# A change to a kernel

A Trainium2 kernel in Tile for eight cores. Each change is traced through the code before it is run; then its result is given, and at the end why.

## The inputs

From the reference program:

~~~python
D_MODEL = 1024
BATCH = 1
SEQ = 1024
DEPTH = 2
CHUNK = 64
SSD_HEADS = 16
SSD_HEAD_DIM = 64
SSD_INNER = SSD_HEADS * SSD_HEAD_DIM
SSD_GROUPS = 2
SSD_STATE = 128
SSD_CONV = 4
SSD_CHUNK = CHUNK
SSD_CONV_DIM = SSD_INNER + 2 * SSD_GROUPS * SSD_STATE
SGU_BLOCK = 128
SGU_GROUPS = 8
SGU_WIDTH = 1024
SGU_GROUP_DIM = SGU_WIDTH // SGU_GROUPS
EVEN_IN = SSD_INNER + SSD_CONV_DIM + SSD_HEADS + 2 * SGU_WIDTH
EVEN_MIX = SSD_INNER + SGU_WIDTH
DIFF_HEADS = 8
DIFF_HEAD_DIM = 64
DIFF_V_DIM = 2 * DIFF_HEAD_DIM
DIFF_QK = DIFF_HEADS * 2 * DIFF_HEAD_DIM
Q_BLOCK = 128
D_FF = 4 * D_MODEL
DEEPNORM_ALPHA = (2 * DEPTH) ** 0.25
DEEPNORM_BETA = (8 * DEPTH) ** -0.25
N_EVEN = (DEPTH + 1) // 2
N_ODD = DEPTH // 2
LN_EPS = 1e-5
kernel_name = 'hybrid_ssd_sgu_diffattn_deepnorm'
~~~

The reference program's inputs, by name, type and shape, before any split over the cores:

~~~text
x: bfloat16 [1, 1024, 1024]
even_w_in: bfloat16 [1, 1024, 4624]
even_conv_w: bfloat16 [1, 4, 1536]
even_conv_b: bfloat16 [1, 1536]
even_dt_bias: bfloat16 [1, 16]
even_a_log: bfloat16 [1, 16]
even_d: bfloat16 [1, 16]
even_ssd_norm_w: bfloat16 [1, 1024]
even_sgu_ln_g: bfloat16 [1, 1024]
even_sgu_ln_b: bfloat16 [1, 1024]
even_sgu_w: bfloat16 [1, 8, 128, 128]
even_sgu_b: bfloat16 [1, 8, 128]
even_w_out: bfloat16 [1, 2048, 1024]
odd_w_qkv: bfloat16 [1, 1024, 3072]
odd_lambda_q1: bfloat16 [1, 64]
odd_lambda_k1: bfloat16 [1, 64]
odd_lambda_q2: bfloat16 [1, 64]
odd_lambda_k2: bfloat16 [1, 64]
odd_subln_w: bfloat16 [1, 128]
odd_w_out: bfloat16 [1, 1024, 1024]
ln_mix_g: bfloat16 [2, 1024]
ln_mix_b: bfloat16 [2, 1024]
ln_ffn_g: bfloat16 [2, 1024]
ln_ffn_b: bfloat16 [2, 1024]
mlp_w_up: bfloat16 [2, 1024, 4096]
mlp_w_down: bfloat16 [2, 4096, 1024]
~~~

## The kernel

This version passes the check below. Parts that the changes do not touch are left out, as marked.

~~~python
import contextlib
import math
import ml_dtypes
import numpy as np
import concourse.bass as bass
import concourse.tile as tile
from concourse import mybir
from concourse.libnrt import (
    PhysicalAddress,
    get_dma_mask_from_physical,
    logical_to_physical_core_id,
)
BF = mybir.dt.bfloat16
F32 = mybir.dt.float32
ALU = mybir.AluOpType
ACT = mybir.ActivationFunctionType
AX = mybir.AxisListType
GROUPS = [list(range(8))]
P = 128
ALPHA = 4.0 ** 0.25
EPS = 1e-5
LAM_INIT = 0.8 - 0.6 * math.exp(-0.3)
def input_shard_spec():
    r = ("core_a", "core_b", "hbm")
    return {
        "even_dt_bias": (None, r),
        "even_a_log": (None, r),
        "even_d": (None, r),
        "mlp_w_up": (None, None, "hbm"),
        "mlp_w_down": (None, "hbm", None),
    }
def chip_cores(arm):
    me = arm.logical % 8
    base = arm.logical - me
    return me, [logical_to_physical_core_id(base + q, arm.node_id_4, trn_type="TRN2") for q in range(8)]
def engines_of(mask, n):
    m, got = 0, 0
    for e in range(16):
        if mask >> e & 1 and got < n:
            m |= 1 << e
            got += 1
    return m
def send_to(cc, sem, phys, mask, src, dst):
    pa = PhysicalAddress.from_phys(phys)
    return bass.RemoteDMATransfer(
        dma_engine_mask=mask, srcs=[src], dsts=[bass.Dst(dst, rid=pa.rid, pnc=pa.pnc, write_sem=sem.sem)]
    )
def alltoall_send(tc, cc, moves):
    for arm in tc.SwitchCoreId([mybir.EngineType.Pool], n=128):
        me, phys = chip_cores(arm)
        for sem, dst, src in moves:
            far = [q for q in range(8) if get_dma_mask_from_physical(phys[me], phys[q]) != 0xFFFF]
            taken, ts = 0, []
            for q in far + [q for q in range(8) if q not in far]:
                m = engines_of(get_dma_mask_from_physical(phys[me], phys[q]) & ~taken, 2)
                taken |= m
                ts.append(send_to(cc, sem, phys[q], m, src[:, q, :], dst[:, me, :]))
            cc.remote_dma_fused(ts)
    def wait():
        for sem, dst, _ in moves:
            cc.wait_inc(sem, 16, acquire=[dst])
    return wait
def alltoall(tc, cc, moves):
    alltoall_send(tc, cc, moves)()
def swap_pair(tc, cc, moves):
    for arm in tc.SwitchCoreId([mybir.EngineType.Pool], n=128):
        me, phys = chip_cores(arm)
        for sem, dst, src in moves:
            cc.remote_dma_fused([send_to(cc, sem, phys[me ^ 1], 0xFFFF, src, dst)])
    for sem, dst, _ in moves:
        cc.wait_inc(sem, 16, acquire=[dst])
def gather_first(tc, moves):
    every = [d for ds, _ in moves for d in ds]
    with tc.collective(replica_groups=GROUPS, shared_outs=every, sems=2 * len(moves)) as cc:
        for arm in tc.SwitchCoreId([mybir.EngineType.Pool], n=128):
            me, phys = chip_cores(arm)
            for i, (dsts, src) in enumerate(moves):
                m = get_dma_mask_from_physical(phys[me], phys[0])
                cc.remote_dma_fused([send_to(cc, cc.sems[2 * i + me // 4], phys[0], m, src, dsts[me])])
        for arm in tc.SwitchCoreId([mybir.EngineType.Pool], n=128):
            me, phys = chip_cores(arm)
            if me == 0:
                for i, (dsts, _) in enumerate(moves):
                    for g in range(2):
                        ranks = range(4 * g, 4 * g + 4)
                        n = sum(bin(get_dma_mask_from_physical(phys[q], phys[0])).count("1") for q in ranks)
                        cc.wait_inc(cc.sems[2 * i + g], n, acquire=[dsts[q] for q in ranks])
def bc(ap, pos, n):
    a = ap.unsqueeze(pos)
    s = list(a.shape)
    s[pos] = n
    return a.broadcast_to(s)
def kernel(tc, ins, outs):
    nc = tc.nc
# ... lines 95 to 99 left out
    w_out1 = ins["odd_w_out"][0]
    pid = nc.partition_id()
    g4 = pid // 4
    i = np.arange(128)
    cst = np.zeros((128, 4, 128), np.float32)
    cst[:, 0] = np.eye(128)
    cst[:, 1] = (i[:, None] <= i[None, :])
    cst[:, 2] = (i[:, None] > i[None, :])
    cst[:, 3] = 1.0
    cst_d = nc.inline_tensor(cst.astype(ml_dtypes.bfloat16), "cst_tab")
# ... lines 110 to 117 left out
    for h in range(8):
        d = i[None, :] - i[:, None]
        corr[h] = np.where(d > 0, -2.0 * slopes[h] * d, 0.0)
        corr[h][(i[None, :] // 64) > (i[:, None] // 64)] = -1e30
    corr_d = nc.inline_tensor(corr.astype(ml_dtypes.bfloat16), "corr_tab")
    with (
        tc.sbuf_pool(name="const", bufs=1) as cp,
        tc.sbuf_pool(name="wts", bufs=9) as wp1,
        tc.sbuf_pool(name="work", bufs=1) as sp,
        tc.sbuf_pool(name="tmp", bufs=2) as tp,
        tc.psum_pool(name="psA0", bufs=2) as pa0,
        contextlib.ExitStack() as late,
    ):
        def s2(name):
            return sp.tile([P, 8, 128], BF, name=name, tag="s2", bufs=10)
        ssd_scope = contextlib.ExitStack()
        ssp = ssd_scope.enter_context(tc.sbuf_pool(name="ssd", bufs=1))
        def load(dst, src, eng=None):
            return (eng or nc.sync).dma_start(out=dst, in_=src)
        y_rcv = sp.tile([P, 8, 128], BF, name="y_rcv")
        cc_y = contextlib.ExitStack()
        cy = cc_y.enter_context(tc.collective(replica_groups=GROUPS, sems=1, shared_outs=[y_rcv[:]]))
        pcnt = [0]
        def psA(dt=F32):
            pcnt[0] += 1
            pool = pools[pcnt[0] % len(pools)]
            return pool.tile([P, 512] if dt == F32 else [P, 1024], dt, name="psA", tag="psA")
        pbs = contextlib.ExitStack()
        pa1 = pbs.enter_context(tc.psum_pool(name="psA1", bufs=2))
        pb = pbs.enter_context(tc.psum_pool(name="psB", bufs=2))
        pools = [pa0, pa1]
        def narrow():
            pbs.close()
            pn = pbs.enter_context(tc.psum_pool(name="psN", bufs=6, reuse_waits="tile"))
            pools[:] = [pa0, pn, pn, pn]
        def psB():
            return pb.tile([P, 1024], F32, name="psB", tag="psB")
        mhalf = cp.tile([P, 1], F32, name="mhalf")
        nc.vector.memset(mhalf[:], -0.5)
        epsb = cp.tile([P, 1], F32, name="epsb")
        nc.vector.memset(epsb[:], EPS)
        last = [None]
        def mm(*a, **k):
            last[0] = nc.tensor.matmul(*a, **k)
            return last[0]
        def tr(*a, **k):
            last[0] = nc.tensor.transpose(*a, **k)
            return last[0]
        def keep_warm(n, ps=None):
            ps = ps or psA()
            order = mybir.DependencyInfo(mybir.DependencyClass.NoSync, mybir.DependencyReason.SCHED_ONLY)
            for _ in range(n):
                prev = last[0] and last[0].ins.name
                mm(ps[:], lhsT=ident, rhs=consts[:].rearrange("p a b -> p (a b)"), start=True, stop=True)
                if prev:
                    tc.add_manual_dep(last[0].ins, prev, order, reason="keep PE warm")
        def rsqrt_act(out, v, scale=1.0):
            nc.scalar.activation(out, v, ACT.Ln, bias=epsb[:], scale=scale)
            nc.scalar.activation(out, out, ACT.Exp, scale=-0.5)
        def rsqrt(v):
            nc.gpsimd.tensor_tensor(out=v, in0=v, in1=mhalf[:].broadcast_to(list(v.shape)), op=ALU.pow)
        nc.scalar.preload_act_table_set("natural_log_exp_and_others")
        consts = cp.tile([P, 4, 128], BF, name="consts")
        nc.sync.dma_start(out=consts[:], in_=cst_d[:])
        ident, tri, low, ones = (consts[:, j, :] for j in range(4))
        x_sb = [ssp.tile([P, 1024], BF, name="x_sb", tag="x_sb", bufs=4) for _ in range(8)]
        wssd = ssp.tile([P, 8, 514], BF, name="wssd", tag="wssd")
# ... lines 185 to 195 left out
        hp = cp.tile([P, 3, 2], BF, name="hp")
# ... lines 197 to 199 left out
        prm = cp.tile([P, 128], BF, name="prm")
# ... lines 201 to 206 left out
        prm2 = cp.tile([P, 128], BF, name="prm2")
        nc.gpsimd.memset(prm2[:], 0.0)
        for j, nme in enumerate(("ln_mix_g", "ln_mix_b", "ln_ffn_g", "ln_ffn_b")):
            nc.gpsimd.dma_start(
                out=prm2[16 * j : 16 * j + 16, :], in_=ins[nme][:, :].rearrange("l (j p) -> (l j) p", p=P)
            )
        nc.gpsimd.dma_start(out=prm2[64:72, :], in_=ins["even_ssd_norm_w"][0].rearrange("(j p) -> j p", p=P))
        nc.gpsimd.dma_start(out=prm2[72:73, :], in_=ins["odd_subln_w"][:, :])
        lams = cp.tile([P, 4, 64], BF, name="lams")
        for j, nme in enumerate(("q1", "k1", "q2", "k2")):
            nc.gpsimd.dma_start(out=lams[:, j, :], in_=ins[f"odd_lambda_{nme}"][0].partition_broadcast(P))
        def rowbc(ap, n, name):
            tl = cp.tile([P, n], BF, name=name)
            nc.sync.dma_start(out=tl[:], in_=ap.partition_broadcast(P))
            return tl
        def cols(w, c0):
            return w.rearrange("(k p) n -> p k n", p=P)[:, :, c0 : c0 + 512]
        def rows(w, r0):
            return w[r0 : r0 + 512, :].rearrange("(k p) n -> p k n", p=P)
        U0 = 2576
        queue = [(f"u{j}", cols(w_in, U0 + 512 * j)) for j in (2, 3, 0, 1)]
        queue += [(f"wo0_{r}", rows(w_out0, 512 * r)) for r in (2, 3, 0, 1)]
        def queue_mlp(l):
            for q in range(4):
                queue.append((f"up{l}_{q}", cols(ins["mlp_w_up"][l], 512 * q)))
            for q in range(4):
                queue.append((f"dn{l}_{q}", rows(ins["mlp_w_down"][l], 512 * q)))
        queue_mlp(0)
        for nme, c0 in (("k", 1024), ("q", 0), ("v", 2048)):
            for q in range(2):
                queue.append((f"{nme}{q}", cols(w_qkv, c0 + 512 * q)))
        queue += [(f"wo1_{r}", rows(w_out1, 512 * r)) for r in range(2)]
        queue_mlp(1)
        W, wpool = {}, {}
        def feed(pool, gate=None):
            if not queue:
                return
            nme, src = queue.pop(0)
            tl = pool.tile(list(src.shape), BF, name="wchunk", tag="wchunk")
            W[nme], wpool[nme] = tl, pool
            if gate is not None:
                nc.gpsimd.tensor_copy(out=tl[0:1, 0, 0:1], in_=gate)
            load(tl[:], src)
        def done(nme, gate=None):
            feed(wpool[nme], gate)
        xT = ssp.tile([P, 8, 1024], BF, name="xT")
        ev = [0]
        def evac(dst, src):
            ev[0] += 1
            if ev[0] % 2:
                nc.vector.tensor_copy(out=dst, in_=src)
            else:
                nc.scalar.copy(out=dst, in_=src)
        def transpose8(dst, src, split=False):
            pt = psA(BF)
            for k in range(8):
                tr(pt[:, k * 128 : (k + 1) * 128], src[:, k * 128 : (k + 1) * 128], ident)
            p3 = pt[:].rearrange("p (k t) -> p k t", k=8)
            if split:
                nc.vector.tensor_copy(out=dst[:, 0:5], in_=p3[:, 0:5])
                nc.scalar.copy(out=dst[:, 5:8], in_=p3[:, 5:8])
            else:
                evac(dst, p3)
        pre = ssp.tile([P, 3, 1027], BF, name="pre")
        nc.vector.memset(pre[:, :, 0:3], 0.0)
        xbc = ssp.tile([P, 3, 1024], BF, name="xbc")
        zs = ssp.tile([P, 1024], BF, name="zs")
        for t in range(2):
            feed(wp1)
        slg = rowbc(ins["even_sgu_ln_g"][0], 1024, "slg")
        slb = rowbc(ins["even_sgu_ln_b"][0], 1024, "slb")
        sgw = cp.tile([P, 8, 128], BF, name="sgw")
        nc.sync.dma_start(out=sgw[:], in_=ins["even_sgu_w"][0].rearrange("g t s -> t g s"))
        sgb = cp.tile([1, 8, 128], BF, name="sgb")
        nc.sync.dma_start(out=sgb[:], in_=ins["even_sgu_b"][:, :, :])
        for t in range(2):
            feed(wp1)
        for t in range(5):
            feed(wp1)
        corr_t = cp.tile([P, 128], BF, name="corr_t")
        nc.sync.dma_start(out=corr_t[:], in_=corr_d[bass.ds(pid, 1)].rearrange("o p k -> (o p) k"))
        fing = rowbc(ins["ln_ffn_g"][1], 1024, "fing")
        finb = rowbc(ins["ln_ffn_b"][1], 1024, "finb")
        dt_ps = psB()
        def in_dt(b):
            for k in range(8):
                mm(
                    dt_ps[:, b * 2 : b * 2 + 2], lhsT=xT[:, k, b * 128 : (b + 1) * 128], rhs=wssd[:, k, 512:514],
                    start=k == 0, stop=k == 7,
                )
        def in_proj(j, halves=(0, 1)):
            for half in halves:
                sl = slice(half * 512, half * 512 + 512)
                ps = psA()
                for k in range(8):
                    mm(
                        ps[:], lhsT=wssd[:, k, j * 128 : (j + 1) * 128], rhs=xT[:, k, sl], start=k == 0, stop=k == 7
                    )
                if j < 2:
                    nc.scalar.copy(out=pre[:, j, 3 + half * 512 : 515 + half * 512], in_=ps[:])
                elif j == 2:
                    nc.vector.tensor_copy(out=pre[:, j, 3 + half * 512 : 515 + half * 512], in_=ps[:])
                else:
                    nc.scalar.activation(zs[:, sl], ps[:], ACT.Silu)
        def conv_dve(j):
            acc = ssp.tile([P, 1024], F32, name="acc", tag="acc", bufs=2)
            nc.vector.tensor_scalar(
                out=acc[:], in0=pre[:, j, 0:1024], scalar1=convw[:, j, 0:1], scalar2=None, op0=ALU.mult
            )
            for q in range(1, 4):
                nc.vector.scalar_tensor_tensor(
                    out=acc[:], in0=pre[:, j, q : q + 1024], scalar=convw[:, j, q : q + 1], in1=acc[:],
                    op0=ALU.mult, op1=ALU.add,
                )
            nc.scalar.activation(xbc[:, j, :], acc[:], ACT.Silu, bias=convb[:, j : j + 1])
        def conv(j):
            for half in range(2):
                ps = psA()
                for q in range(4):
                    mm(
                        ps[:], lhsT=dgw[:, q, :], rhs=pre[:, j, half * 512 + q : half * 512 + q + 512],
                        start=q == 0, stop=q == 3,
                    )
                nc.scalar.activation(
                    xbc[:, j, half * 512 : half * 512 + 512], ps[:], ACT.Silu, bias=convb[:, j : j + 1]
                )
        with tc.manual_schedule(engines={mybir.EngineType.PE}):
            for half in range(2):
                for b in range(half * 4, half * 4 + 4):
                    transpose8(xT[:, :, b * 128 : (b + 1) * 128], x_sb[b], True)
                if half == 0:
                    in_proj(0, (0,))
                for b in range(half * 4, half * 4 + 4):
                    in_dt(b)
            in_proj(0, (1,))
        pcol = cp.tile([P, 16], F32, name="pcol")
        pt = psA(BF)
        tr(pt[:, 0:128], prm[:], ident)
        nc.vector.tensor_copy(out=pcol[:], in_=pt[:, 0:16])
        convw = pcol[:, 0:12].rearrange("p (j q) -> p j q", q=4)
        convb = pcol[:, 12:15]
        alph = cp.tile([P, 128], BF, name="alph")
        nc.vector.tensor_scalar(out=alph[:], in0=ident, scalar1=ALPHA, scalar2=None, op0=ALU.mult)
        dgw = cp.tile([P, 4, 128], BF, name="dgw")
        for j in (2,):
            for q in range(4):
                nc.vector.tensor_scalar(
                    out=dgw[:, q, :], in0=ident, scalar1=convw[:, j, q : q + 1], scalar2=None, op0=ALU.mult
                )
        dgd = cp.tile([P, 128], BF, name="dgd")
        nc.gpsimd.tensor_tensor(out=dgd[0:64, :], in0=ident[0:64, :], in1=hp[0:64, 2, 0:1].broadcast_to([64, 128]), op=ALU.mult)
        nc.gpsimd.tensor_tensor(out=dgd[64:128, :], in0=ident[64:128, :], in1=hp[64:128, 2, 1:2].broadcast_to([64, 128]), op=ALU.mult)
        dtr = cp.tile([P, 8, 2], F32, name="dtr")
        nc.vector.tensor_tensor(
            out=dtr[:], in0=dt_ps[:, 0:16].rearrange("p (c h) -> p c h", h=2), in1=bc(hp[:, 0, :], 1, 8), op=ALU.add
        )
        sp1 = cp.tile([P, 16], F32, name="sp1")
        dtr2 = dtr[:].rearrange("p c h -> p (c h)")
        nc.vector.tensor_scalar(out=sp1[:], in0=dtr2, scalar1=-1.0, scalar2=None, op0=ALU.mult)
        nc.vector.tensor_tensor(out=sp1[:], in0=sp1[:], in1=dtr2, op=ALU.min)
        nc.scalar.activation(sp1[:], sp1[:], ACT.Exp)
        nc.scalar.activation(sp1[:], sp1[:], ACT.Ln, bias=1.0)
        dt = cp.tile([P, 16], F32, name="dt")
        nc.vector.scalar_tensor_tensor(out=dt[:], in0=dtr2, scalar=0.0, in1=sp1[:], op0=ALU.max, op1=ALU.add)
        av = cp.tile([P, 2], F32, name="av")
        nc.scalar.activation(av[:], hp[:, 1, :], ACT.Exp)
        lp = cp.tile([P, 2, 64], F32, name="lp")
        nc.gpsimd.tensor_tensor(out=lp[:], in0=lams[:, 0::2, :], in1=lams[:, 1::2, :], op=ALU.mult)
        ls = cp.tile([P, 2], F32, name="ls")
        nc.vector.tensor_reduce(out=ls[:], in_=lp[:], axis=AX.X, op=ALU.add)
        nlam = cp.tile([P, 1], F32, name="nlam")
        nc.scalar.activation(ls[:], ls[:], ACT.Exp)
        da = cp.tile([P, 16], F32, name="da")
# ... lines 380 to 383 left out
        R2 = [ssp.tile([P, 2, 4, 128], BF, name="R2", tag="x_sb", bufs=4) for _ in range(4)]
        for e in range(16):
            Rh, Rl = R2[e // 4][:, 0, e % 4, :], R2[e // 4][:, 1, e % 4, :]
            nc.vector.tensor_scalar(out=Rh, in0=tri, scalar1=da[:, e : e + 1], scalar2=None, op0=ALU.mult)
            nc.vector.scalar_tensor_tensor(
                out=Rl, in0=tri, scalar=da[:, e : e + 1], in1=Rh, op0=ALU.mult, op1=ALU.subtract
            )
        in_proj(1)
        DT = ssp.tile([P, 16, 128], BF, name="DT")
        EA = ssp.tile([P, 16, 128], BF, name="EA")
        eend = cp.tile([P, 16], F32, name="eend")
        for q in range(4):
            for lhs, dst in ((low, DT), (ones, EA)):
                ps = psA()
                mm(ps[:], lhsT=lhs, rhs=R2[q][:, 0], start=True, stop=False)
                mm(ps[:], lhsT=lhs, rhs=R2[q][:, 1], start=False, stop=True)
                p3 = ps[:].rearrange("p (c t) -> p c t", t=128)
                nc.scalar.activation(dst[:, q * 4 : q * 4 + 4, :], p3, ACT.Exp)
                if dst is EA:
                    nc.scalar.activation(eend[:, q * 4 : q * 4 + 4], p3[:, :, 127], ACT.Exp)
        in_proj(2)
        for j in range(2):
            conv_dve(j)
        conv(2)
        in_proj(3)
        nc.vector.tensor_scalar(
            out=nlam[:], in0=ls[:, 1:2], scalar1=ls[:, 0:1], scalar2=-LAM_INIT, op0=ALU.subtract, op1=ALU.add
        )
        pcol2 = cp.tile([P, 80], F32, name="pcol2")
        pt = psA(BF)
        tr(pt[:, 0:128], prm2[:], ident)
        nc.vector.tensor_copy(out=pcol2[:], in_=pt[:, 0:80])
        nwf = pcol2[:, 64:72]
        subc = cp.tile([P, 1], F32, name="subc")
        nc.vector.tensor_scalar(out=subc[:], in0=pcol2[:, 72:73], scalar1=1.0 - LAM_INIT, scalar2=None, op0=ALU.mult)
        def lncols(which, l):
            o = 32 * which + 8 * l
            return pcol2[:, o : o + 8], pcol2[:, o + 16 : o + 24]
        xoT = s2("xoT")
        nc.vector.tensor_copy(out=xoT[:], in_=xT[:, :, bass.ds(pid * 128, 128)])
        pt = psA(BF)
        for c in range(8):
            tr(pt[:, c * 128 : (c + 1) * 128], xbc[:, 0, c * 128 : (c + 1) * 128], ident)
        xdt = ssp.tile([P, 16, 64], BF, name="xdt", tag="x_sb", bufs=4)
        nc.vector.tensor_tensor(
            out=xdt[:], in0=pt[:].rearrange("p (c d) -> p c d", d=64), in1=bc(dt[:], 2, 64), op=ALU.mult
        )
        xw = ssp.tile([P, 16, 64], BF, name="xw", tag="x_sb", bufs=4)
        nc.vector.tensor_tensor(out=xw[:], in0=xdt[:], in1=bc(DT[:, :, 127], 2, 64), op=ALU.mult)
        Bt = ssp.tile([P, 8, 128], BF, name="Bt", tag="x_sb", bufs=4)
        pt = psA(BF)
        for c in range(8):
            tr(pt[:, c * 128 : (c + 1) * 128], xbc[:, 1, c * 128 : (c + 1) * 128], ident)
        evac(Bt[:], pt[:].rearrange("p (c n) -> p c n", n=128))
        cbm = ssp.tile([P, 8, 128], BF, name="cbm", tag="x_sb", bufs=4)
        cb_ps = psB()
        for c in range(8):
            cs = slice(c * 128, (c + 1) * 128)
            mm(cb_ps[:, cs], lhsT=xbc[:, 1, cs], rhs=xbc[:, 2, cs], start=True, stop=True)
        nc.vector.tensor_tensor(
            out=cbm[:], in0=cb_ps[:].rearrange("p (c t) -> p c t", t=128), in1=bc(tri, 1, 8), op=ALU.mult
        )
        MT = ssp.tile([P, 8, 2, 128], BF, name="MT")
        CE = ssp.tile([P, 8, 2, 128], BF, name="CE")
        c_v = xbc[:, 2, :].rearrange("p (c t) -> p c t", t=128)
        DT4 = DT[:].rearrange("p (c h) t -> p c h t", h=2)
        EA4 = EA[:].rearrange("p (c h) t -> p c h t", h=2)
        for h in range(2):
            nc.vector.tensor_tensor(out=MT[:, :, h, :], in0=cbm[:], in1=DT4[:, :, h, :], op=ALU.mult)
            nc.gpsimd.tensor_tensor(out=CE[:, :, h, :], in0=c_v, in1=EA4[:, :, h, :], op=ALU.mult)
        s_ps = psB()
        for c in range(7):
            mm(
                s_ps[:, c * 128 : (c + 1) * 128], lhsT=Bt[:, c, :],
                rhs=xw[:, 2 * c : 2 * c + 2, :].rearrange("p h d -> p (h d)"), start=True, stop=True,
            )
        st = ssp.tile([P, 16, 64], F32, name="st", tag="acc", bufs=2)
        nc.vector.tensor_copy(out=st[:, 0:2, :], in_=s_ps[:, 0:128].rearrange("p (h d) -> p h d", d=64))
        for c in range(1, 7):
            for h in range(2):
                e = 2 * c + h
                nc.vector.scalar_tensor_tensor(
                    out=st[:, e, :], in0=st[:, e - 2, :], scalar=eend[:, e : e + 1],
                    in1=s_ps[:, e * 64 : (e + 1) * 64], op0=ALU.mult, op1=ALU.add,
                )
        prev = ssp.tile([P, 14, 64], BF, name="prev")
        nc.vector.tensor_copy(out=prev[:], in_=st[:, 0:14, :])
        vf = [tp.tile([P, 512], F32, name=f"vf{q}", tag=f"mixed{q}", bufs=1) for q in range(2)]
        for q in range(2):
            ps = psA()
            for k in range(8):
                mm(ps[:], lhsT=xoT[:, k, :], rhs=W[f"u{2 + q}"][:, k, :], start=k == 0, stop=k == 7)
            nc.scalar.activation(vf[q][:], ps[:], ACT.Gelu)
        def ln_stats(src, act=True):
            stt = tp.tile([P, len(src), 6], F32, name="lnst", tag=f"lnst{len(src)}", bufs=1)
            for q, ap in enumerate(src):
                nc.vector.bn_stats(out=stt[:, q, :], in_=ap)
            mv = tp.tile([P, 2], F32, name="lnmv", tag="lnmv")
            nc.vector.bn_aggr(out=mv[:], in_=stt[:].rearrange("p a b -> p (a b)"))
            rs = tp.tile([P, 1], F32, name="lnrs", tag="lnrs")
            if act:
                rsqrt_act(rs[:], mv[:, 1:2])
            else:
                nc.gpsimd.tensor_scalar(out=rs[:], in0=mv[:, 1:2], scalar1=EPS, scalar2=None, op0=ALU.add)
                rsqrt(rs[:])
            return mv, rs
        def ln_nb(mv, rs):
            nb = tp.tile([P, 2], F32, name="lnnb", tag="lnnb")
            nc.vector.tensor_scalar(out=nb[:, 1:2], in0=mv[:, 0:1], scalar1=-1.0, scalar2=None, op0=ALU.mult)
            nc.scalar.mul(nb[:, 0:1], nb[:, 1:2], rs[:])
            return nb[:, 0:1]
        def ln_T(src, which, l, dst):
            g, b = lncols(which, l)
            mv, rs = ln_stats(src)
            xh = tp.tile([P, 1024], BF, name="lnxh", tag="lnxh")
            nb = ln_nb(mv, rs)
            c0, pieces = 0, []
            for ap in src:
                n = ap.shape[1]
                step = 256 if c0 == 0 else n
# ... lines 504 to 527 left out
        HALVES = ((0, 512), (512, 512))
        PIECES = ((0, 512), (512, 256), (768, 256))
        def add_resid(ps, hT, c0, n):
            for k in range(c0 // 128, (c0 + n) // 128):
                mm(
                    ps[:, k * 128 - c0 : (k + 1) * 128 - c0], lhsT=hT[:, k, :], rhs=alph[:], start=False, stop=False,
                    skip_group_check=True,
                )
        def proj(parts, hT=None, spans=HALVES):
            out_ = []
            for c0, n in spans:
                ps = psA()[:, 0:n]
                for q, (lt, w) in enumerate(parts):
                    mm(
                        ps, lhsT=lt, rhs=w[:, c0 : c0 + n], start=q == 0,
                        stop=q == len(parts) - 1, skip_group_check=True,
                    )
                    if q == 0 and hT is not None:
                        add_resid(ps, hT, c0, n)
                out_.append(ps)
            return out_
        vb = sp.tile([P, 1024], BF, name="vb", tag="s2", bufs=10)
        mv, rs = ln_stats([vf[0][:], vf[1][:]], False)
        for q in range(2):
            nc.vector.tensor_scalar(
# ... lines 553 to 559 left out
        nc.vector.memset(wT[64:128, :, 0:64], 0.0)
        y_snd = s2("y_snd")
        y_ps = psB()
        for half in range(2):
            sl = slice(half * 512, half * 512 + 512)
            mm(
                y_ps[:, sl], lhsT=dgd[:], rhs=xbc[:, 0, sl], start=True, stop=False, skip_group_check=True
            )
            for c in range(half * 4, half * 4 + 4):
                cs = slice(c * 128, (c + 1) * 128)
                for h in range(2):
                    o = y_ps[h * 64 : (h + 1) * 64, cs]
                    mm(
                        o, lhsT=xdt[:, 2 * c + h, :], rhs=MT[:, c, h, :], start=False, stop=c == 0,
                        skip_group_check=True,
                    )
                    if c:
                        mm(
                            o, lhsT=prev[:, 2 * c - 2 + h, :], rhs=CE[:, c, h, :], start=False, stop=True,
                            skip_group_check=True,
                        )
            nc.vector.tensor_tensor(
                out=y_snd[:, half * 4 : half * 4 + 4, :], in0=y_ps[:, sl].rearrange("p (c t) -> p c t", t=128),
                in1=zs[:, sl].rearrange("p (c t) -> p c t", t=128), op=ALU.mult,
            )
        y_wait = alltoall_send(tc, cy, [(cy.sems[0], y_rcv[:], y_snd[:])])
        with tc.manual_schedule(engines={mybir.EngineType.Activation}):
            uT = s2("uT")
            for q in range(2):
                ps = psA()
                for j in range(4):
                    for k in range(8):
# ... lines 592 to 599 left out
        y_wait()
        cc_y.close()
        for q in (2, 3, 0, 1):
            done(f"u{q}", y_rcv[0:1, 0, 0:1])
        ssd_scope.close()
        lq = late.enter_context(tc.sbuf_pool(name="late", bufs=1, reuse_waits="tile"))
        wp2 = late.enter_context(tc.sbuf_pool(name="wts2", bufs=3, reuse_waits="tile"))
        rcv = {nme: lq.tile([P, 8, 128], BF, name=f"rcv_{nme}") for nme in ("k", "q", "o")}
        va = lq.tile([P, 8, 132], BF, name="rcv_v")
        nc.gpsimd.memset(va[:, :, 128:129], 1.0)
        hp2 = [lq.tile([P, 2, 8, 128], BF, name=f"hp2_{l}") for l in range(2)]
        f_rcv = [lq.tile([P, 1024], BF, name=f"f_rcv{l}") for l in range(2)]
        cc_late = contextlib.ExitStack()
        cc = cc_late.enter_context(
            tc.collective(
                replica_groups=GROUPS, sems=8,
                shared_outs=[t[:] for t in rcv.values()] + [va[:, :, 0:128]] + [t[:, 1] for t in hp2] + [t[:] for t in f_rcv],
            )
        )
        sem = dict(zip(("v", "k", "q", "o", "h0", "h1", "f0", "f1"), cc.sems))
# ... lines 620 to 636 left out
        mixed = [tp.tile([P, 512], F32, name=f"mixed{n}", tag=f"mixed{n}", bufs=1) for n in range(2)]
# ... lines 638 to 653 left out
        rr = cp.tile([P, 2], F32, name="rr")
# ... lines 655 to 662 left out
        part = tp.tile([P, 512], F32, name="part", tag="rl")
# ... lines 664 to 671 left out
        def mlp(l, gated):
# ... lines 673 to 681 left out
            aT = lq.tile([P, 16, 2, 128], BF, name=f"aT{l}", tag="aT")
            def up(ps, q, slots):
                for j in range(2):
                    f = 2 * q + j
                    for k in range(8):
                        mm(
                            ps[:, j * 256 + slots.start * 128 : j * 256 + slots.stop * 128],
                            lhsT=W[f"up{l}_{f // 4}"][:, k, (f % 4) * 128 : (f % 4 + 1) * 128],
                            rhs=h2t[:, slots, k, :], start=k == 0, stop=k == 7,
                        )
# ... lines 692 to 694 left out
            for q in range(8):
# ... lines 696 to 701 left out
                rl = tp.tile([P, 512], F32, name="rl", tag="rl")
# ... lines 703 to 706 left out
            f_snd = sp.tile([P, 1024], BF, name="f_snd", tag="s2", bufs=10)
# ... lines 708 to 738 left out
        def augmented():
            for m in range(2):
                aug = 64 - m * 64
                qt = lq.tile([P, 1024], BF, name=f"qa{m}")
                kt = lq.tile([P, 1024], BF, name=f"ka{m}")
# ... lines 744 to 753 left out
        ps = mlp(0, [f"wo0_{r}" for r in (2, 3, 0, 1)])
# ... lines 755 to 791 left out
        pbs.close()
        pb = pbs.enter_context(tc.psum_pool(name="psS", bufs=2, reuse_waits="tile"))
        po = pbs.enter_context(tc.psum_pool(name="psO", bufs=1, reuse_waits="tile"))
        pm = pbs.enter_context(tc.psum_pool(name="psM", bufs=1, reuse_waits="tile"))
        units = [(blk, m) for blk in (7, 1, 6, 2, 5, 3, 4, 0) for m in range(2)]
        nmx, PTs, ops, ofs = {}, {}, {}, {}
        def scores(u):
            blk, m = u
            ps = psB()
            n, d = (blk + 1) * 128, blk * 128
            qs = slice(d, n)
            for c0 in range(0, d, 512):
                c1 = min(d, c0 + 512)
                mm(ps[:, c0:c1], lhsT=qa[m][:, qs], rhs=ka[m][:, c0:c1], start=True, stop=True)
            mm(ps[:, d:n], lhsT=qa[m][:, qs], rhs=ka[m][:, d:n], start=True, stop=False)
            mm(ps[:, d:n], lhsT=ident, rhs=corr_t[:], start=False, stop=True)
            nm = nmx[u] = tp.tile([P, 1], BF, name="nm", tag="nm", bufs=4)
            nc.vector.tensor_reduce(out=nm[:], in_=ps[:, 0:n], axis=AX.X, op=ALU.max, negate=True)
        def max_row(u):
            blk, m = u
            row = slice(64 - m * 64, 65 - m * 64)
            ps = pm.tile([P, 512], F32, name="psM", tag="psM")
            mm(ps[row, 0:128], lhsT=nmx.pop(u)[:], rhs=ident, start=True, stop=True)
            dst = qa[m][row, blk * 128 : (blk + 1) * 128]
            nc.vector.tensor_copy(out=dst, in_=ps[row, 0:128])
        def probs(u):
            blk, m = u
            qs = slice(blk * 128, (blk + 1) * 128)
            PT = PTs[u] = lq.tile([P, 8, 128], BF, name="PT", tag="PT", bufs=4)
            for c0 in range(0, blk + 1, 4):
                cn = min(4, blk + 1 - c0)
                ps = pa0.tile([P, 512], F32, name="psA", tag="psA")
# ... lines 824 to 834 left out
        def attend(u):
            blk, m = u
            if m == 0:
# ... lines 838 to 842 left out
                else:
                    ops[blk] = po.tile([P, 512], F32, name="psO", tag="psO")[:, 0:258]
            PT = PTs.pop(u)
# ... lines 846 to 851 left out
        def combine(blk):
            i = blk < 4
            if not i:
                o2s["o2"] = tp.tile([P, 2, 258], F32, name="o2", tag="o2")
# ... lines 856 to 863 left out
            r1 = tp.tile([P, 2, 2], F32, name="r1", tag="r1", bufs=4)
# ... lines 865 to 867 left out
            o1 = tp.tile([P, 2, 128], F32, name="o1", tag="o1")
            osq = tp.tile([P, 128], F32, name="osq", tag="osq")
            ss = tp.tile([P, 2], F32, name="ss", tag="ss", bufs=4)
# ... lines 871 to 880 left out
            for b, k in enumerate((o2s["blk"], blk)):
                on = tp.tile([P, 128], BF, name="on", tag="on", bufs=5)
# ... lines 883 to 886 left out
        def turn(*runs):
            if len(ofs) == 4:
                pt = pb.tile([P, 2048], BF, name="psB", tag="psB")
            else:
                pt = pm.tile([P, 1024], BF, name="psM", tag="psM")
# ... lines 892 to 901 left out
        for t in range(len(units) + 8):
            with tc.manual_schedule(engines={mybir.EngineType.PE}):
# ... lines 904 to 915 left out
                if t == 20:
                    turn((5,), (3,))
                    keep_warm(4, pa0.tile([P, 512], F32, name="psA", tag="psA"))
# ... lines 919 to 924 left out
        ps = proj([(o_rcv[:, j, :], W[f"wo1_{j // 4}"][:, j % 4, :]) for j in range(8)], hT, PIECES)
        keep_warm(7)
        ln_T(ps, 0, 1, hp2[1][:, 0])
        ps = mlp(1, ["wo1_0", "wo1_1"])
        mv, rs = ln_stats(ps)
        nb = ln_nb(mv, rs)
        h4 = [sp.tile([P, 512], BF, name=f"h4_{n}") for n in range(2)]
        fx = tp.tile([P, 512], F32, name="fx", tag="mixed0", bufs=1)
        fxb = sp.tile([P, 512], BF, name="fxb")
# ... lines 934 to 947 left out
        fin = [wp1.tile([P, 8, 512], BF, name="wchunk", tag="wchunk") for _ in range(2)]
# ... lines 949 to 958 left out
~~~

## The check

Each version is built for the chip and then run in the instruction-level simulator with its race detector on. The run must end, and the outputs must be finite and agree with the reference within bounds. A version can fail by a data race, a semaphore race, a deadlock, NaN or inf, wrong values, a read of memory that it has not written, or a refusal by the build. The simulator fills memory that was never written with NaN and refuses most reads of bytes that still belong to an earlier tile. Tile gives a tile its slot at its first write; tiles of one tag take their slots in the order in which the code first writes them, while other ready work may be reordered; a deadlock over slots is found when the kernel is built.

## Change 1, to the kernel above

~~~diff
--- before.py
+++ after.py
@@ -62,6 +62,18 @@
     return wait
 def alltoall(tc, cc, moves):
     alltoall_send(tc, cc, moves)()
+def allgather4_send(tc, cc, sem, dst, src):
+    for arm in tc.SwitchCoreId([mybir.EngineType.Pool], n=128):
+        me, phys = chip_cores(arm)
+        ranks = range(me // 4 * 4, me // 4 * 4 + 4)
+        masks = {q: get_dma_mask_from_physical(phys[me], phys[q]) for q in ranks}
+        taken, ts = 0, []
+        for q in sorted(ranks, key=lambda q: bin(masks[q]).count("1")):
+            m = engines_of(masks[q] & ~taken, 4)
+            taken |= m
+            ts.append(send_to(cc, sem, phys[q], m, src, dst[:, me % 4]))
+        cc.remote_dma_fused(ts)
+    cc.wait_inc(sem, 16, acquire=[dst])
 def swap_pair(tc, cc, moves):
     for arm in tc.SwitchCoreId([mybir.EngineType.Pool], n=128):
         me, phys = chip_cores(arm)
@@ -135,8 +147,9 @@
         def load(dst, src, eng=None):
             return (eng or nc.sync).dma_start(out=dst, in_=src)
         y_rcv = sp.tile([P, 8, 128], BF, name="y_rcv")
+        bc_rcv = ssp.tile([P, 4, 2, 256], BF, name="bc_rcv")
         cc_y = contextlib.ExitStack()
-        cy = cc_y.enter_context(tc.collective(replica_groups=GROUPS, sems=1, shared_outs=[y_rcv[:]]))
+        cy = cc_y.enter_context(tc.collective(replica_groups=GROUPS, sems=2, shared_outs=[y_rcv[:], bc_rcv[:]]))
         pcnt = [0]
         def psA(dt=F32):
             pcnt[0] += 1
@@ -249,7 +262,9 @@
             load(tl[:], src)
         def done(nme, gate=None):
             feed(wpool[nme], gate)
-        xT = ssp.tile([P, 8, 1024], BF, name="xT")
+        xTp = ssp.tile([P, 8, 1028], BF, name="xTp")
+        nc.vector.memset(xTp[:, :, 0:4], 0.0)
+        xT = xTp[:, :, 4:1028]
         ev = [0]
         def evac(dst, src):
             ev[0] += 1
@@ -267,22 +282,20 @@
                 nc.scalar.copy(out=dst[:, 5:8], in_=p3[:, 5:8])
             else:
                 evac(dst, p3)
-        pre = ssp.tile([P, 3, 1027], BF, name="pre")
-        nc.vector.memset(pre[:, :, 0:3], 0.0)
-        xbc = ssp.tile([P, 3, 1024], BF, name="xbc")
+        pre = ssp.tile([P, 1027], BF, name="pre")
+        nc.vector.memset(pre[:, 0:3], 0.0)
+        xc = ssp.tile([P, 1024], BF, name="xc")
+        xq = ssp.tile([P, 8, 260], BF, name="xq")
+        preq = ssp.tile([P, 2, 260], BF, name="preq")
+        bc_snd = ssp.tile([P, 2, 256], BF, name="bc_snd")
         zs = ssp.tile([P, 1024], BF, name="zs")
-        for t in range(2):
-            feed(wp1)
+        feed(wp1)
         slg = rowbc(ins["even_sgu_ln_g"][0], 1024, "slg")
         slb = rowbc(ins["even_sgu_ln_b"][0], 1024, "slb")
         sgw = cp.tile([P, 8, 128], BF, name="sgw")
         nc.sync.dma_start(out=sgw[:], in_=ins["even_sgu_w"][0].rearrange("g t s -> t g s"))
         sgb = cp.tile([1, 8, 128], BF, name="sgb")
         nc.sync.dma_start(out=sgb[:], in_=ins["even_sgu_b"][:, :, :])
-        for t in range(2):
-            feed(wp1)
-        for t in range(5):
-            feed(wp1)
         corr_t = cp.tile([P, 128], BF, name="corr_t")
         nc.sync.dma_start(out=corr_t[:], in_=corr_d[bass.ds(pid, 1)].rearrange("o p k -> (o p) k"))
         fing = rowbc(ins["ln_ffn_g"][1], 1024, "fing")
@@ -302,34 +315,41 @@
                     mm(
                         ps[:], lhsT=wssd[:, k, j * 128 : (j + 1) * 128], rhs=xT[:, k, sl], start=k == 0, stop=k == 7
                     )
-                if j < 2:
-                    nc.scalar.copy(out=pre[:, j, 3 + half * 512 : 515 + half * 512], in_=ps[:])
-                elif j == 2:
-                    nc.vector.tensor_copy(out=pre[:, j, 3 + half * 512 : 515 + half * 512], in_=ps[:])
+                if j == 0:
+                    nc.scalar.copy(out=pre[:, 3 + half * 512 : 515 + half * 512], in_=ps[:])
                 else:
                     nc.scalar.activation(zs[:, sl], ps[:], ACT.Silu)
-        def conv_dve(j):
-            acc = ssp.tile([P, 1024], F32, name="acc", tag="acc", bufs=2)
-            nc.vector.tensor_scalar(
-                out=acc[:], in0=pre[:, j, 0:1024], scalar1=convw[:, j, 0:1], scalar2=None, op0=ALU.mult
-            )
+        def conv_x():
+            acc = ssp.tile([P, 1024], F32, name="acc", tag="acc", bufs=1)
+            nc.vector.tensor_scalar(out=acc[:], in0=pre[:, 0:1024], scalar1=convw[:, 0, 0:1], scalar2=None, op0=ALU.mult)
             for q in range(1, 4):
                 nc.vector.scalar_tensor_tensor(
-                    out=acc[:], in0=pre[:, j, q : q + 1024], scalar=convw[:, j, q : q + 1], in1=acc[:],
+                    out=acc[:], in0=pre[:, q : q + 1024], scalar=convw[:, 0, q : q + 1], in1=acc[:],
                     op0=ALU.mult, op1=ALU.add,
                 )
-            nc.scalar.activation(xbc[:, j, :], acc[:], ACT.Silu, bias=convb[:, j : j + 1])
-        def conv(j):
-            for half in range(2):
+            nc.scalar.activation(xc[:], acc[:], ACT.Silu, bias=convb[:, 0:1])
+        def in_proj_bc():
+            for j in range(2):
+                ps = psA()
+                for k in range(8):
+                    mm(
+                        ps[:, 0:260], lhsT=wssd[:, k, (j + 1) * 128 : (j + 2) * 128], rhs=xq[:, k, :],
+                        start=k == 0, stop=k == 7,
+                    )
+                if j:
+                    nc.scalar.copy(out=preq[:, j, :], in_=ps[:, 0:260])
+                else:
+                    nc.vector.tensor_copy(out=preq[:, j, :], in_=ps[:, 0:260])
+        def conv_bc():
+            for j in range(2):
                 ps = psA()
                 for q in range(4):
-                    mm(
-                        ps[:], lhsT=dgw[:, q, :], rhs=pre[:, j, half * 512 + q : half * 512 + q + 512],
-                        start=q == 0, stop=q == 3,
-                    )
-                nc.scalar.activation(
-                    xbc[:, j, half * 512 : half * 512 + 512], ps[:], ACT.Silu, bias=convb[:, j : j + 1]
-                )
+                    mm(ps[:, 0:256], lhsT=dgw[:, j, q, :], rhs=preq[:, j, q + 1 : q + 257], start=q == 0, stop=q == 3)
+                nc.scalar.activation(bc_snd[:, j, :], ps[:, 0:256], ACT.Silu, bias=convb[:, j + 1 : j + 2])
+        def b_of(c):
+            return bc_rcv[:, c // 2, 0, (c % 2) * 128 : (c % 2 + 1) * 128]
+        def c_of(c):
+            return bc_rcv[:, c // 2, 1, (c % 2) * 128 : (c % 2 + 1) * 128]
         with tc.manual_schedule(engines={mybir.EngineType.PE}):
             for half in range(2):
                 for b in range(half * 4, half * 4 + 4):
@@ -338,21 +358,27 @@
                     in_proj(0, (0,))
                 for b in range(half * 4, half * 4 + 4):
                     in_dt(b)
+            pcol = cp.tile([P, 16], F32, name="pcol")
+            pt = psA(BF)
+            tr(pt[:, 0:128], prm[:], ident)
             in_proj(0, (1,))
-        pcol = cp.tile([P, 16], F32, name="pcol")
-        pt = psA(BF)
-        tr(pt[:, 0:128], prm[:], ident)
         nc.vector.tensor_copy(out=pcol[:], in_=pt[:, 0:16])
         convw = pcol[:, 0:12].rearrange("p (j q) -> p j q", q=4)
         convb = pcol[:, 12:15]
+        nc.vector.tensor_copy(out=xq[:], in_=xTp[:, :, bass.ds((pid % 4) * 256, 260)])
+        dgw = ssp.tile([P, 2, 4, 128], BF, name="dgw")
+        for j in range(2):
+            for q in range(4):
+                nc.vector.tensor_scalar(
+                    out=dgw[:, j, q, :], in0=ident, scalar1=convw[:, j + 1, q : q + 1], scalar2=None, op0=ALU.mult
+                )
+        in_proj_bc()
+        conv_bc()
+        allgather4_send(tc, cy, cy.sems[1], bc_rcv[:], bc_snd[:])
+        for t in range(8):
+            feed(wp1, bc_rcv[0:1, 0, 0, 0:1])
         alph = cp.tile([P, 128], BF, name="alph")
         nc.vector.tensor_scalar(out=alph[:], in0=ident, scalar1=ALPHA, scalar2=None, op0=ALU.mult)
-        dgw = cp.tile([P, 4, 128], BF, name="dgw")
-        for j in (2,):
-            for q in range(4):
-                nc.vector.tensor_scalar(
-                    out=dgw[:, q, :], in0=ident, scalar1=convw[:, j, q : q + 1], scalar2=None, op0=ALU.mult
-                )
         dgd = cp.tile([P, 128], BF, name="dgd")
         nc.gpsimd.tensor_tensor(out=dgd[0:64, :], in0=ident[0:64, :], in1=hp[0:64, 2, 0:1].broadcast_to([64, 128]), op=ALU.mult)
         nc.gpsimd.tensor_tensor(out=dgd[64:128, :], in0=ident[64:128, :], in1=hp[64:128, 2, 1:2].broadcast_to([64, 128]), op=ALU.mult)
@@ -388,7 +414,6 @@
             nc.vector.scalar_tensor_tensor(
                 out=Rl, in0=tri, scalar=da[:, e : e + 1], in1=Rh, op0=ALU.mult, op1=ALU.subtract
             )
-        in_proj(1)
         DT = ssp.tile([P, 16, 128], BF, name="DT")
         EA = ssp.tile([P, 16, 128], BF, name="EA")
         eend = cp.tile([P, 16], F32, name="eend")
@@ -401,10 +426,7 @@
                 nc.scalar.activation(dst[:, q * 4 : q * 4 + 4, :], p3, ACT.Exp)
                 if dst is EA:
                     nc.scalar.activation(eend[:, q * 4 : q * 4 + 4], p3[:, :, 127], ACT.Exp)
-        in_proj(2)
-        for j in range(2):
-            conv_dve(j)
-        conv(2)
+        conv_x()
         in_proj(3)
         nc.vector.tensor_scalar(
             out=nlam[:], in0=ls[:, 1:2], scalar1=ls[:, 0:1], scalar2=-LAM_INIT, op0=ALU.subtract, op1=ALU.add
@@ -423,7 +445,7 @@
         nc.vector.tensor_copy(out=xoT[:], in_=xT[:, :, bass.ds(pid * 128, 128)])
         pt = psA(BF)
         for c in range(8):
-            tr(pt[:, c * 128 : (c + 1) * 128], xbc[:, 0, c * 128 : (c + 1) * 128], ident)
+            tr(pt[:, c * 128 : (c + 1) * 128], xc[:, c * 128 : (c + 1) * 128], ident)
         xdt = ssp.tile([P, 16, 64], BF, name="xdt", tag="x_sb", bufs=4)
         nc.vector.tensor_tensor(
             out=xdt[:], in0=pt[:].rearrange("p (c d) -> p c d", d=64), in1=bc(dt[:], 2, 64), op=ALU.mult
@@ -433,31 +455,33 @@
         Bt = ssp.tile([P, 8, 128], BF, name="Bt", tag="x_sb", bufs=4)
         pt = psA(BF)
         for c in range(8):
-            tr(pt[:, c * 128 : (c + 1) * 128], xbc[:, 1, c * 128 : (c + 1) * 128], ident)
+            tr(pt[:, c * 128 : (c + 1) * 128], b_of(c), ident)
         evac(Bt[:], pt[:].rearrange("p (c n) -> p c n", n=128))
         cbm = ssp.tile([P, 8, 128], BF, name="cbm", tag="x_sb", bufs=4)
         cb_ps = psB()
         for c in range(8):
             cs = slice(c * 128, (c + 1) * 128)
-            mm(cb_ps[:, cs], lhsT=xbc[:, 1, cs], rhs=xbc[:, 2, cs], start=True, stop=True)
+            mm(cb_ps[:, cs], lhsT=b_of(c), rhs=c_of(c), start=True, stop=True)
         nc.vector.tensor_tensor(
             out=cbm[:], in0=cb_ps[:].rearrange("p (c t) -> p c t", t=128), in1=bc(tri, 1, 8), op=ALU.mult
         )
         MT = ssp.tile([P, 8, 2, 128], BF, name="MT")
         CE = ssp.tile([P, 8, 2, 128], BF, name="CE")
-        c_v = xbc[:, 2, :].rearrange("p (c t) -> p c t", t=128)
+        c_v = bc_rcv[:, :, 1, :].rearrange("p q (a t) -> p q a t", t=128)
+        EA5 = EA[:].rearrange("p (q a h) t -> p q a h t", a=2, h=2)
         DT4 = DT[:].rearrange("p (c h) t -> p c h t", h=2)
-        EA4 = EA[:].rearrange("p (c h) t -> p c h t", h=2)
         for h in range(2):
             nc.vector.tensor_tensor(out=MT[:, :, h, :], in0=cbm[:], in1=DT4[:, :, h, :], op=ALU.mult)
-            nc.gpsimd.tensor_tensor(out=CE[:, :, h, :], in0=c_v, in1=EA4[:, :, h, :], op=ALU.mult)
+            nc.gpsimd.tensor_tensor(
+                out=CE[:, :, h, :].rearrange("p (q a) t -> p q a t", a=2), in0=c_v, in1=EA5[:, :, :, h, :], op=ALU.mult
+            )
         s_ps = psB()
         for c in range(7):
             mm(
                 s_ps[:, c * 128 : (c + 1) * 128], lhsT=Bt[:, c, :],
                 rhs=xw[:, 2 * c : 2 * c + 2, :].rearrange("p h d -> p (h d)"), start=True, stop=True,
             )
-        st = ssp.tile([P, 16, 64], F32, name="st", tag="acc", bufs=2)
+        st = ssp.tile([P, 16, 64], F32, name="st", tag="acc", bufs=1)
         nc.vector.tensor_copy(out=st[:, 0:2, :], in_=s_ps[:, 0:128].rearrange("p (h d) -> p h d", d=64))
         for c in range(1, 7):
             for h in range(2):
@@ -563,7 +587,7 @@
         for half in range(2):
             sl = slice(half * 512, half * 512 + 512)
             mm(
-                y_ps[:, sl], lhsT=dgd[:], rhs=xbc[:, 0, sl], start=True, stop=False, skip_group_check=True
+                y_ps[:, sl], lhsT=dgd[:], rhs=xc[:, sl], start=True, stop=False, skip_group_check=True
             )
             for c in range(half * 4, half * 4 + 4):
                 cs = slice(c * 128, (c + 1) * 128)
~~~

### Trace

**1. The diff, hunk by hunk.**
- New `allgather4_send`: fused remote DMA to four ranks, then a Pool wait for 16.
- New `bc_rcv` [P,4,2,256] in `ssp`; `cy` gets `sems=2` and a second shared output.
- `xT` becomes columns 4:1028 of `xTp` [P,8,1028], columns 0:4 zeroed.
- `pre` and `xbc` shrink to `pre` and `xc`; `xq`, `preq`, `bc_snd` are new.
- Early feeds go from nine to one; eight gated feeds follow the gather.
- `in_proj` keeps j=0 and j=3; `conv_x`, `in_proj_bc`, `conv_bc`, `b_of`, `c_of` are new.
- The `prm` transpose moves into the PE block; `dgw` moves to `ssp` as [P,2,4,128].
- B/C readers switch to `bc_rcv`; tag `acc` falls to one slot; `dgd`'s matmul reads `xc`.

**2. Semaphore count of the gather.** For core 5, `ranks` is 4..7, each transfer has `engines_of(masks[q] & ~taken, 4)`, and `dst[:, me % 4]` is `dst[:, 1]`. The constants of `alltoall_send` are 8 senders × 2 engines = 16; here 4 senders × 4 engines = 16. `gather_first` likewise counts one increment per mask bit. Could a restricted mask run out of free engines and give fewer than four? Smaller masks choose first, and full masks then take what is left: with no short mask, 0-3, 4-7, 8-11, 12-15. Two restricted targets sharing eight engines still get four each. The mask table is not printed, and the Trainium skill does not give it. A mask too small, or a shared one too crowded, would leave the receiver below 16 and hang; no printed line shows such a mask. This remains a residual risk.

**3. Is the wait crossed or shared?** `sems[0]` serves y, `sems[1]` serves only this gather. Each is waited for once, at 16, which is also the total it receives. Pool runs the send arm first, then `cc.wait_inc(sem, 16, acquire=[dst])`. The send needs `bc_snd`, which needs `xq`, `dgw`, `prm` and `wssd`; none depends on Pool work after the wait. Every core sends before it waits, so the printed code has no cycle.

**4. Who may write `bc_rcv`, and when.** `ssp` is opened before the tile is made, and `bc_rcv[:]` is declared in `shared_outs` on entry to `cy`. Each sender owns a distinct index 0..3. Nothing later overwrites it before `cc_y.close()`, and `ssd_scope.close()` follows that. Local readers follow the acquire.

**5. Token window.** Token τ lies at `xTp` column τ+4. For pid%4=0, `ds(0,260)` covers four zeros and tokens 0..255. For 1 it covers tokens 252..511; for 3, columns 768..1027, the last column of 1028. Column i of `preq` is token 256r−4+i. Output t with tap q reads `q + 1 + t`, token 256r+t−3+q, exactly the old `pre[t+q]`. The largest index is 3+257=260, exclusive, and fits. The padding comes from `nc.vector.memset(xTp[:, :, 0:4], 0.0)`, before the copy on the same tile. For r=0 the projection of zeros is zero, as in the removed padding.

**6. Do ranks 0..3 really share B and C?** There are 16 heads over 8 cores and `SSD_GROUPS = 2`: cores 0..3 share group 0, cores 4..7 group 1. The loads of `wssd` and `prm` are left out; `g4 = pid // 4` matches that split. Columns 128:256 and 256:384 go to j=0 (B) and j=1 (C), with `convw[:, j + 1]` and `convb[:, j + 1]`. This agrees with the old xbc indices 1 and 2. `in_proj(3)` still reads 384:512 for z.

**7. Chunk indices.** `b_of(0)` is rank 0, columns 0:128; `b_of(3)` is rank 1, 128:256; `b_of(7)` is rank 3, 128:256. These are tokens 0, 384 and 896 onward, as required. For `CE`, c=2q+a, and `EA5` has e=4q+2a+h=2c+h. All three views are [P,4,2,128]. Is that too many dimensions for `tensor_tensor`? The Trainium skill's page on DVE scalar operands names that layout as three 3-D patterns, and its SBUF page says partitions come from dim 0 separately. Three free dims fit. All operands lie in SBUF, so Pool may read them.

**8. The moved transpose and PSUM slots.** psA tiles 1-4 are transposes, 5 is `in_proj`, 6-9 transposes, 10 `pt`, 11 `in_proj`. Odd tiles use `pa1`, even ones `pa0`, two slots each. Tile 10 waits for tile 6, tile 11 for tile 7; both are evacuated by Vector and Scalar copies that need no later PE work. Tiles 12-15 are the B/C ones; 14 waits for tile 10, released by the `pcol` copy traced before it. Does `prm` arrive late enough to block PE in a cycle? Its tile precedes the block; its loads are partly left out, but nothing shown makes them need PE. The outputs, 260 and 256 fp32 columns, take 1040 and 1024 bytes of one 2048-byte bank.

**9. The `acc` slot.** `conv_x` fills one [P,1024] F32 tile, read last by the Silu into `xc`. `st` takes the same 4096 bytes afterwards. That Silu waits on nothing from `st`, so one slot suffices.

**10. Weight feeds.** One feed plus eight makes the old nine, in queue order, into nine slots. Each gated tile is first written by a Pool copy from acquired `bc_rcv`, then overwritten by its load; the shared tile orders the two. `W["u2"]` and the others have their first matmul later. `fing` and `corr_t` do not depend on them.

**11. Space.** In `ssp`: `bc_rcv` +4096, `xTp` +64, `xq` +4160, `preq` +1040, `bc_snd` +1024, `dgw` +2048; `pre` −4108, `xbc` to `xc` −4096, `acc` −4096. That is +132, against −1024 in `cp`. The net falls before padding.

**12. Names, dtypes and the dynamic slice.** `xT` is now an access pattern; slicing one is already done with `ident[0:64, :]`. Taking `xoT` by `bass.ds(pid * 128, 128)` adds the 4-column offset and ends at 1028. `pid % 4` has range 0..3; whether the builder supports the operator is not shown, though `pid // 4` is used. `prm` is bf16, so its taps pass into bf16 `dgw` without further rounding. B moves from fp32 taps on Vector to PE accumulation in fp32, as C already did.

**13. Weighing.** No failure follows from the printed lines. The riskiest new access is the peers' remote write into `bc_rcv`; `cc.wait_inc(sem, 16, acquire=[dst])`, with 4×4 increments, closes it. What remains is a short engine mask, which would hang, or a builder objection to the dynamic slice. The forecast is a pass.

Verdict before the run: it passes the check (chance of passing: 82 in 100).

### Result

The version passed the check.

## Why change 1 passed

A near version was refused by the build:

~~~text
ValueError: Not enough space for pool "ssd" with 75.96875 kb per partition, max_allocated=0 in MemoryType.SB. There was 73.625 kb per partition left
Pool allocated at kernel.py:146
~~~

From that version to this one:

~~~diff
--- before.py
+++ after.py
@@ -321,5 +321,5 @@
                     nc.scalar.activation(zs[:, sl], ps[:], ACT.Silu)
         def conv_x():
-            acc = ssp.tile([P, 1024], F32, name="acc", tag="acc", bufs=2)
+            acc = ssp.tile([P, 1024], F32, name="acc", tag="acc", bufs=1)
             nc.vector.tensor_scalar(out=acc[:], in0=pre[:, 0:1024], scalar1=convw[:, 0, 0:1], scalar2=None, op0=ALU.mult)
             for q in range(1, 4):
@@ -482,5 +482,5 @@
                 rhs=xw[:, 2 * c : 2 * c + 2, :].rearrange("p h d -> p (h d)"), start=True, stop=True,
             )
-        st = ssp.tile([P, 16, 64], F32, name="st", tag="acc", bufs=2)
+        st = ssp.tile([P, 16, 64], F32, name="st", tag="acc", bufs=1)
         nc.vector.tensor_copy(out=st[:, 0:2, :], in_=s_ps[:, 0:128].rearrange("p (h d) -> p h d", d=64))
         for c in range(1, 7):
~~~

SBUF space is where this could most easily have broken. The change adds `xq`, `preq`, `bc_snd`, `bc_rcv` and a larger `dgw` to the pool `ssd`, which lives together with `const`, `wts`, `work` and `tmp`.

The near version differs only in `tag="acc", bufs=2`, at `acc` and at `st`. The build refused it: `ssd` needed 75.96875 kb and 73.625 kb was left, so it was 2.34375 kb over. One `acc` slot is 1024 fp32 values, 4 kb. With `bufs=1` the pool needs 71.96875 kb and 1.65625 kb stays free. The rule is the message's: a pool must fit in what is left per partition.

One slot is enough because the tag's remaining tiles, `acc` and `st`, use it in turn. `conv_dve` made a tile for j=0 and another for j=1; `conv_x` makes one. Its last reader is the Silu into `xc`. `st` is first written after that in code order, and nothing that Silu needs comes from `st`, so the slot is handed over without a cycle.

The gather holds too: each receiver expects 16, four senders use up to four engines each, and `acquire=[dst]` makes later uses of `bc_rcv` wait for the count. The simulator pass does not show a chip run (not run).

The trace in hindsight. The forecast was right. Steps 11 and 9 decided it. Step 11 recounts correctly: 12432 bytes added in `ssd`, 12300 removed, +132, and −1024 in `const`, so −892 net. With two `acc` slots the net would be +3204, which the refusal shows did not fit.

Step 1's "then a Pool wait for 16" and step 3's "Pool runs the send arm first, then `cc.wait_inc(...)`" are false: by default the call executes nothing and holds no engine; later accesses to `bc_rcv` wait. The absence of a cycle still stands.

The pass settles two doubts for the simulated cores: the engine masks of step 2 gave the count, and `pid % 4` in step 12 builds. Step 6 rested partly on the left-out loads of `wssd` and `prm`.

To carry over. When a change adds buffers to a nearly full SBUF pool, sum bytes per partition over every tag times its bufs, and where a tag's bufs falls to 1, check that the tile's last use, read or write, does not depend on the next tile of that tag.
